# A change to a kernel

A Trainium2 kernel in raw Bass. Each change is traced through the code before it is run; then its result is given, and at the end why.

## The inputs

From the reference program:

~~~python
D_MODEL = 1024
BATCH = 1
SEQ = 1024
DEPTH = 2
CTX_LEN = 256
GRID_W = 64
NORM_EPS = 1e-6
N_MOD = 6
MIX_WIDTH = D_MODEL
SC_WIDTH = MIX_WIDTH // 2
SC_CONV = 3
SC_PAD_LEFT = 1
GLA_HEADS = 4
GLA_VALUE = MIX_WIDTH // 2
GLA_DV = GLA_VALUE // GLA_HEADS
GLA_DK = GLA_DV // 2
GLA_KEY = GLA_HEADS * GLA_DK
GLA_RANK = 16
GLA_TAU = 16.0
GLA_CHUNK = 64
EVEN_SIZES = (SC_WIDTH, SC_WIDTH, SC_WIDTH, GLA_KEY, GLA_VALUE)
EVEN_KV_SIZES = (GLA_KEY, GLA_VALUE, GLA_RANK, GLA_RANK)
EVEN_KV_START = 3 * SC_WIDTH + GLA_KEY + GLA_VALUE
EVEN_IN = EVEN_KV_START + GLA_KEY + GLA_VALUE + 2 * GLA_RANK
EVEN_OUT = SC_WIDTH + GLA_VALUE
LRU_WIDTH = MIX_WIDTH // 2
LRU_HEADS = 4
LRU_HEAD_DIM = LRU_WIDTH // LRU_HEADS
LRU_CONV = 4
LRU_PAD_LEFT = 2
LRU_C = 8.0
SG_WIDTH = MIX_WIDTH // 2
SG_GROUPS = 4
SG_GROUP_DIM = SG_WIDTH // SG_GROUPS
SG_CHUNK = 128
ODD_SIZES = (LRU_WIDTH, LRU_WIDTH, SG_WIDTH, SG_WIDTH)
ODD_IN = 2 * LRU_WIDTH + 2 * SG_WIDTH
N_EXPERTS = 16
~~~

The reference program's inputs, by name, type and shape:

~~~text
x: float32 [1, 1024, 1024]
c: float32 [1, 1024]
ctx: float32 [1, 256, 1024]
c_ctx: float32 [1024]
ada_w: float32 [2, 1024, 6144]
ada_b: float32 [2, 6144]
norm_mix_g: float32 [2, 1024]
norm_ffn_g: float32 [2, 1024]
norm_final_g: float32 [1024]
ev_w_in: float32 [1, 1024, 3104]
ev_conv_w: float32 [1, 3, 512]
ev_conv_b: float32 [1, 512]
ev_decay_up: float32 [1, 2, 16, 256]
ev_decay_b: float32 [1, 2, 256]
ev_norm_g: float32 [1, 512]
ev_w_out: float32 [1, 1024, 1024]
od_w_in: float32 [1, 1024, 2048]
od_conv_w: float32 [1, 4, 512]
od_conv_b: float32 [1, 512]
od_gate_a_w: float32 [1, 2, 4, 128, 128]
od_gate_a_b: float32 [1, 2, 512]
od_gate_x_w: float32 [1, 2, 4, 128, 128]
od_gate_x_b: float32 [1, 2, 512]
od_lambda: float32 [1, 2, 512]
od_sg_norm_g: float32 [1, 512]
od_sg_w: float32 [1, 4, 128, 128]
od_sg_b: float32 [1, 4, 128]
od_w_out: float32 [1, 1024, 1024]
moe_router: float32 [2, 1024, 16]
moe_w_gate: float32 [2, 16, 1024, 1024]
moe_w_up: float32 [2, 16, 1024, 1024]
moe_w_down: float32 [2, 16, 1024, 1024]
~~~

## The kernel

This version passes the check below. Parts that the changes do not touch are left out, as marked.

~~~python
from contextlib import ExitStack
import concourse.bass as bass
from concourse import mybir
F32 = mybir.dt.float32
F32R = mybir.dt.float32r
U32 = mybir.dt.uint32
ALU = mybir.AluOpType
ACT = mybir.ActivationFunctionType
AXX = mybir.AxisListType.X
P = 128
D = 1024
KC = D // P
TL = 8
TC = 2
NT = TL + TC
T = NT * P
LAT = TL * P
CTX = TC * P
BANK = 512
# ... lines 20 to 22 left out
CHUNK = 64
# ... lines 24 to 28 left out
NE = 16
# ... lines 30 to 36 left out
VEC = {}
# ... lines 38 to 44 left out
def build(nc, I, out, upto=99, dbg=None):
    ctx = ExitStack()
    with ctx:
        def sem(name):
            return ctx.enter_context(nc.semaphore(name))
        def sb(name, words, dt=F32):
            return ctx.enter_context(nc.sbuf_tensor(name, [P, words], dt))
# ... lines 52 to 55 left out
        ident = sb("ident", P)
        ones = sb("ones", P)
        vcol = sb("vcol", P)
        adab = sb("adab", 96)
        silc = sb("silc", 16)
        modc = sb("modc", 192)
        scg = sb("scg", 64)
        bc, bc_r = sb_twice("bc", 4 * D)
        maskf = bc[:, 0:P]
        maskb = bc[:, P:2 * P]
        chunk0 = bc[:, 256:256 + T]
        lrT = bc[:, 1536:1536 + T]
# ... lines 68 to 74 stand in the diff
        lruc = sb("lruc", 24)
        epsc = sb("epsc", 1)
# ... lines 77 to 83 stand in the diff
        sm = sb("sm", 4 * NE)
        R_H, R_Hr = sb_twice("R_H", KC * T)
        R_C, R_Cr = sb_twice("R_C", KC * T)
        vrow, adab_row = R_C[:, 0:P], R_C[:, P:2 * P]
        R_M, R_Mr = sb_twice("R_M", 15360)
        R_W, R_Wr = sb_twice("R_W", 11264)
        hT = R_H[:, :].rearrange("p (k t) -> p k t", k=KC)
        cat = R_C[:, :].rearrange("p (k t) -> p k t", k=KC)
        vtok = R_M[:, 0:NT * 512].rearrange("p (t n) -> p t n", t=NT)
        kT = R_M[:, 5120:7680].rearrange("p (c t) -> p c t", c=2)
        qT = R_M[:, 7680:10240].rearrange("p (c t) -> p c t", c=2)
        BX = R_M[:, 10240:15360].rearrange("p (c t) -> p c t", c=4)
        ring = [R_W[:, UNIT * s:UNIT * (s + 1)] for s in range(WS)]
        TMP = [R_W[:, 6144 + T * i:6144 + T * (i + 1)] for i in range(4)]
# ... lines 98 to 103 stand in the diff
        TST = R_H[:, 9728:10240].rearrange("p (r b e) -> p r b e", r=2, b=2)
        SQ = [R_W[:, 8192 + 512 * i:8192 + 512 * (i + 1)] for i in range(2)]
        RS = [R_W[:, 9216 + 512 * i:9216 + 512 * (i + 1)] for i in range(2)]
        XC = R_M[:, 0:5120].rearrange("p (c t) -> p c t", c=4)
        HL = R_M[:, 5120:9216].rearrange("p (c t) -> p c t", c=4)
        vln = R_M[:, 9216:13312].rearrange("p (t n) -> p t n", t=TL)
        sgw = R_M[:, 13312:13824].rearrange("p (g n) -> p g n", g=4)
        sgwT = R_M[:, 13824:14336].rearrange("p (g n) -> p g n", g=4)
        sgb = R_M[:, 14848:15360].rearrange("p (g n) -> p g n", g=4)
# ... lines 113 to 130 left out
        tkv = R_C[:, 9472:9600]
        tki = R_C[:, 9600:9728].bitcast(U32)
        tmo = R_C[:, 8448:9472]
# ... lines 134 to 139 stand in the diff
        xres = nc.dram_tensor("xres", [T, D], F32).ap()
        xnd = nc.dram_tensor("xnd", [T, D], F32).ap()
        x_rows = I["x"].rearrange("b t d -> (b t) d")
        c_rows = I["ctx"].rearrange("b t d -> (b t) d")
        def tok_tile(src_lat, src_ctx, t):
            return src_lat[t * P:(t + 1) * P, :] if t < TL else src_ctx[(t - TL) * P:(t - TL + 1) * P, :]
        ev_in = I["ev_w_in"].rearrange("l (k p) n -> (l p) k n", p=P)
        od_in = I["od_w_in"].rearrange("l (k p) n -> (l p) k n", p=P)
        def ada_unit(l, g, k):
            return ("ada", l, g, k), I["ada_w"][l, k * P:(k + 1) * P, g * 2048:(g + 1) * 2048]
# ... lines 150 to 192 left out
        before = [max([j for j in range(i) if slot_of[j] == slot_of[i]], default=None) for i in range(len(stream))]
# ... lines 194 to 201 left out
        fill = [[("v", 0), ("v", 1), ("v", 2)], [("v", 3), ("v", 4), ("v", 5)], [("v", 6), ("v", 7), ("gb", 0)],
# ... lines 203 to 206 left out
        jobs = even_jobs + odd_jobs
        n_even_jobs = len(even_jobs)
        emptied = {"act": [0], "dve": [0]}
# ... lines 210 to 213 left out
        norm0 = {"mix0": 0, "ffn0": NT, "mix1": 2 * NT, "ffn1": 3 * NT, "final": 3 * NT + TL}
        def sems(names):
            return [sem(n) for n in names.split()]
        s_const, s_zero, s_small = sems("s_const s_zero s_small")
        s_load = [sem(f"s_load{i}") for i in range(WS)]
        s_used, s_vt, s_vc, s_silc = sems("s_used s_vt s_vc s_silc")
        s_adlr, s_adlt, s_adlc = sems("s_adlr s_adlt s_adlc")
        s_adar, s_adat, s_adac, s_scg = sems("s_adar s_adat s_adac s_scg")
        s_diag, s_bcp, s_bc = sems("s_diag s_bcp s_bc")
        s_dv, s_ac, s_po = sems("s_dv s_ac s_po")
        s_xl = sems("s_xl0 s_xl1")
        s_ss, s_sq, s_xn, s_tp, s_hd, s_ha = sems("s_ss s_sq s_xn s_tp s_hd s_ha")
        s_job, s_ja, s_jd, s_vm, s_ve = sems("s_job s_ja s_jd s_vm s_ve")
        s_dx, s_dl, s_eb, s_qk = sems("s_dx s_dl s_eb s_qk")
        s_kt, s_kc, s_up, s_tst, s_sin = sems("s_kt s_kc s_up s_tst s_sin")
        s_at, s_am, s_o, s_osq, s_ms, s_rs, s_of = sems("s_at s_am s_o s_osq s_ms s_rs s_of")
        s_wo = sems("s_wo0 s_wo1")
        s_y, s_x1, s_ob = sems("s_y s_x1 s_ob")
        s_dsc, s_cv, s_sw, s_cat, s_sge, s_lru = sems("s_dsc s_cv s_sw s_cat s_sge s_lru")
        s_el = [sem(f"s_el{i}") for i in range(8)]
        s_hi, s_lo, s_mm, s_txh, s_txl = sems("s_hi s_lo s_mm s_txh s_txl")
        s_gd, s_gdc, s_gi, s_gic, s_si, s_sic = sems("s_gd s_gdc s_gi s_gic s_si s_sic")
        s_tx, s_txd, s_txa, s_sil, s_hid, s_hidc = sems("s_tx s_txd s_txa s_sil s_hid s_hidc")
        s_c1, s_c2, s_c3, s_c4, s_c5, s_c6, s_c7 = sems("s_c1 s_c2 s_c3 s_c4 s_c5 s_c6 s_c7")
# ... lines 238 to 244 stand in the diff
        class Chain:
            def __init__(self, eng, s):
# ... lines 247 to 251 left out
            def do(self, ins):
                self.eng.wait_ge(self.s, self.mark(ins))
        N_CONST = 5
        small = [("c", I["c"], 8), ("c_ctx", I["c_ctx"], 8), ("mix_g", I["norm_mix_g"], 16),
                 ("ffn_g", I["norm_ffn_g"], 16), ("ev_conv_w", I["ev_conv_w"], 12), ("ev_conv_b", I["ev_conv_b"], 4),
                 ("decay_b", I["ev_decay_b"], 4), ("ev_norm_g", I["ev_norm_g"], 4),
                 ("od_conv_w", I["od_conv_w"], 16), ("od_conv_b", I["od_conv_b"], 4),
                 ("gate_a_b", I["od_gate_a_b"], 8), ("gate_x_b", I["od_gate_x_b"], 8), ("lam", I["od_lambda"], 8),
                 ("sg_norm_g", I["od_sg_norm_g"], 4)]
        N_SMALL = len(small) + 1
        DONE_SMALL = 16 * N_SMALL
        def flat(ap):
# ... lines 264 to 272 stand in the diff
        locals_sems = {}
        block = ctx.enter_context(nc.Block())
        used_when, n_ada, n_job = [], 0, 0
        unit_jobs = {}
        for i, (key, _) in enumerate(stream):
# ... lines 278 to 280 left out
            elif key[0] in ("v0", "v1"):
                used_when.append((s_vm, NT))
# ... lines 283 to 325 left out
        def act_late_ada(act):
            act.wait_ge(s_y, NT)
            for a in LATE:
# ... lines 329 to 333 left out
                nc.scalar.copy(late_cols[a - 4], ps[:, 7 - 2 * (a - 4), :]).then_inc(s_adlc, 1)
# ... lines 335 to 343 left out
        def banks_free(pe, j):
            if j >= 2:
                if emptied["act"][j - 1]:
                    pe.wait_ge(s_ja, emptied["act"][j - 1])
                if emptied["dve"][j - 1]:
                    pe.wait_ge(s_jd, emptied["dve"][j - 1])
        def job(pe, j, i, half):
# ... lines 351 to 360 left out
            ins.then_inc(s_job, 1)
        def v_tile(pe, t, unit):
# ... lines 363 to 365 left out
            for k in range(KC):
                ins = pe.matmul(out_, hT[:, k, t * P:(t + 1) * P], v2[:, k, :, :],
# ... lines 368 to 374 stand in the diff
            pe.wait_ge(s_silc, 2)
            for i in range(8):
# ... lines 377 to 380 left out
        def pe_even(pe):
# ... lines 382 to 388 left out
            ins.then_inc(s_job, 1)
# ... lines 390 to 393 left out
            for pd in range(4):
# ... lines 395 to 398 left out
                ins.then_inc(s_job, 1)
# ... lines 400 to 417 left out
                    job(pe, *at)
                    j += 1
# ... lines 420 to 425 stand in the diff
                    n = 5 * p + g
                    if p == 0 and g == 0:
                        pe.wait_ge(s_ja, emptied["act"][n_even_jobs])
                        pe.wait_ge(s_jd, emptied["dve"][n_even_jobs])
                    if n >= 2:
                        pe.wait_ge(s_kc, n - 1)
                    for q in range(4):
                        t, r = 2 * g + q // 2, q % 2
                        ins = pe.transpose(ps[:, n % 2, q * P:(q + 1) * P], BX[:, 2 * r + p, t * P:(t + 1) * P],
                                           ident[:, :])
# ... lines 436 to 486 left out
                def means(g):
# ... lines 488 to 491 left out
                    pe.matmul(ps[:, n % 2, :], ones[:, :], SQ[n % 2], start=True, stop=True).then_inc(s_ms, 1)
# ... lines 493 to 497 left out
                        means(g - 1)
                    outputs(g)
# ... lines 500 to 518 stand in the diff
            pe.wait_ge(s_wo[1], 16 * (l + 1))
            if l == 0:
                pe.wait_ge(s_of, 10)
# ... lines 522 to 528 stand in the diff
                    if i >= 2:
                        pe.wait_ge(s_x1, r0 + i - 1)
                    for c in range(2):
                        for k in range(KC):
                            ins = pe.matmul(ps[:, 4 + 2 * (i % 2) + c, :], src[:, k, i * P:(i + 1) * P],
                                            wout[:, k, c * BANK:(c + 1) * BANK], start=(k == 0), stop=(k == KC - 1))
# ... lines 535 to 549 left out
                if i >= 3:
# ... lines 551 to 554 left out
                    pe.transpose(ps[0:NE, 3, 0:P], sm[:, 32 * (t % 2):32 * (t % 2) + NE], ident[:, :]).then_inc(s_aft, 1)
# ... lines 556 to 560 left out
            pe.transpose(ps[:, 3, 0:ne], tkf[0:ne, :], ident[0:ne, 0:ne]).then_inc(s_tkt, 1)
        def act_root(act, n):
            b = n % 2
            act.wait_ge(s_ss, n + 1)
            nc.scalar.activation(st[:, 4 * b + 1:4 * b + 2], st[:, 4 * b:4 * b + 1], ACT.Sqrt,
                                 bias=epsc[:, 0:1], scale=1.0 / D).then_inc(s_sq, 1)
# ... lines 567 to 586 left out
        def dve_norm(dve, own, n):
            b = n % 2
            dve.wait_ge(s_sq, n + 1)
# ... lines 590 to 592 left out
            nc.vector.tensor_scalar(normed(n), XB[b], st[:, 4 * b + 2:4 * b + 3], None, ALU.mult).then_inc(s_xn, 1)
# ... lines 594 to 602 left out
        def dve_ada_columns(dve, a):
# ... lines 604 to 610 left out
            m3 = modc[:, :].rearrange("p (m w) -> p m w", w=2)
# ... lines 612 to 618 left out
            if g in (0, 2):
                w_, blk, v0 = (0, 8, VEC["mix_g"]) if g == 0 else (1, 32, VEC["ffn_g"])
# ... lines 621 to 628 left out
        def act_even_job(act, own, j):
            kind, b, n, who = jobs[j]
            act.wait_ge(s_job, j + 1)
# ... lines 632 to 644 left out
            ins.then_inc(s_ja, 1)
        def act_decay(act, own, pd):
            t = TMP[2 + pd % 2]
            act.wait_ge(s_dx, pd + 1)
            own.do(nc.scalar.activation(t, t, ACT.Exp, scale=-1.0))
            nc.scalar.activation(t, t, ACT.Ln, bias=1.0).then_inc(s_dl, 1)
        def dve_decay_in(dve, pd):
            j = job_at[("dec", pd, False)]
            dve.wait_ge(s_job, j + 1)
            nc.vector.tensor_scalar(BX[:, pd, :], wide(j % 2, T), vcol[:, VEC["decay_b"] + pd:VEC["decay_b"] + pd + 1],
                                    None, ALU.add).then_inc(s_jd, 1)
            dve.wait_ge(s_jd, emptied["dve"][j + 1])
            nc.vector.scalar_tensor_tensor(out=TMP[2 + pd % 2], in0=BX[:, pd, :], scalar=-1.0, in1=BX[:, pd, :],
                                           op0=ALU.mult, op1=ALU.max).then_inc(s_dx, 1)
        def dve_decay_out(dve, own, pd):
            t, x = TMP[2 + pd % 2], BX[:, pd, :]
            dve.wait_ge(s_dl, pd + 1)
            own.do(nc.vector.scalar_tensor_tensor(out=t, in0=x, scalar=0.0, in1=t, op0=ALU.min, op1=ALU.subtract))
            if pd < 2:
                ins = nc.vector.tensor_tensor_scan(x, chunk0[:, :], t, 0.0, ALU.mult, ALU.add)
            else:
                ins = nc.vector.tensor_tensor_scan(BX[:, pd, ::-1], chunk0[:, :], t[:, ::-1], 0.0, ALU.mult, ALU.add)
            ins.then_inc(s_dsc, 1)
        def dve_even_job(dve, own, j):
            kind, b, n, who = jobs[j]
            dve.wait_ge(s_job, j + 1)
# ... lines 671 to 676 left out
            dve.wait_ge(s_ja, emptied["act"][job_at[("cg", b, False)] + 1])
            nc.vector.tensor_tensor(p, p, w, ALU.mult).then_inc(s_jd, 1)
            dve.wait_ge(s_jd, emptied["dve"][j + 1])
# ... lines 680 to 706 left out
        def dve_decayed(dve, own, p):
            dve.wait_ge(s_eb, p + 1)
            if p == 0:
                dve.wait_ge(s_ja, emptied["act"][n_even_jobs])
# ... lines 711 to 718 left out
        def act_gla(act, own):
            act_exps(act, 0)
            act_exps(act, 1)
            for p in range(2):
# ... lines 723 to 727 left out
                for s in range(NCH - 1):
                    n = NCH * p + s
                    for r in range(2):
# ... lines 731 to 733 left out
                        nc.scalar.activation(SIN[:, r, c1, :], TST[:, r, s % 2, :], ACT.Copy,
                                             scale=dec[:, i:i + 1]).then_inc(s_sin, 1)
                def squares(g):
# ... lines 737 to 742 left out
                    nc.scalar.activation(SQ[n % 2].rearrange("p (h t) -> p h t", h=2), ps[:, 6:8, 0:256],
                                         ACT.Square).then_inc(s_osq, 1)
                def reciprocal_roots(g):
# ... lines 746 to 750 left out
                    nc.scalar.activation(RS[n % 2], RS[n % 2], ACT.Exp, scale=-0.5).then_inc(s_rs, 1)
# ... lines 752 to 756 left out
        def dve_gla(dve, own):
            dve_decayed(dve, own, 0)
            dve_decayed(dve, own, 1)
            dve.wait_ge(s_job, n_even_jobs)
# ... lines 761 to 815 left out
                    gated(g)
                scaled(4)
# ... lines 818 to 836 stand in the diff
            dve.wait_ge(s_bc, 4 if l == 0 else 6)
            ne = 48 if l == 0 else NE
            if l == 0:
                dve.wait_ge(s_o, 10)
            own.do(nc.vector.memset(affT[0:ne, :], -1.0))
            for i in range(nt + 3):
                if i < nt:
# ... lines 844 to 846 left out
                    row = 0 if i < TL else 1
                    own.do(nc.vector.tensor_tensor(y, y, bc[:, row * D:(row + 1) * D], ALU.mult))
                    dve.wait_ge(s_xl[n % 2], 16 * xl_count[n])
                    nc.vector.tensor_tensor(XB[n % 2], XB[n % 2], y, ALU.add).then_inc(s_x1, 1)
                if 1 <= i <= nt:
                    dve_blocks(dve, n0 + i - 1, l, 1, i - 1, 0)
                if 2 <= i <= nt + 1:
# ... lines 854 to 856 left out
                    nc.vector.tensor_scalar(st[:, b + 1:b + 2], st[:, b:b + 1], -1.0, None, ALU.mult).then_inc(s_mx, 1)
# ... lines 858 to 877 left out
            nc.vector.tensor_copy(tkf[0:ne, :], tki[0:ne, :]).then_inc(s_tk, 1)
# ... lines 879 to 886 left out
        def act_wout(act, own, l):
            nt, n0, r0 = (NT, norm0["ffn0"], 0) if l == 0 else (TL, norm0["ffn1"], NT)
            act_gates(act, l)
            for i in range(nt + 3):
# ... lines 891 to 899 left out
                if 2 <= i <= nt + 1:
# ... lines 901 to 904 left out
                    nc.scalar.activation(sm[:, s0:s0 + NE], ps[:, 2, 0:NE], ACT.Exp, bias=st[:, b + 1:b + 2],
                                         accum_out=st[:, b + 2:b + 3]).then_inc(s_ex, 1)
            if l == 0:
                act_late_ada(act)
        def sp_wout(sp, l):
            nt, n0, r0 = (NT, norm0["ffn0"], 0) if l == 0 else (TL, norm0["ffn1"], NT)
            w = (I["ev_w_out"] if l == 0 else I["od_w_out"]).rearrange("l (k p) n -> (l p) k n", p=P)
            if l == 0:
                sp.wait_ge(s_job, n_even_jobs)
# ... lines 914 to 918 left out
            else:
                sp.wait_ge(s_job, len(jobs))
                sp.wait_ge(s_vm, NT + TL)
# ... lines 922 to 925 left out
            if l == 1:
                sp.wait_ge(s_sge, TL)
            for i in range(nt + 1):
                if i < nt:
                    n = n0 + i
                    if i >= 2:
                        sp.wait_ge(s_xst[n % 2], 16 * xst_count[n - 2])
# ... lines 933 to 935 left out
                    sp.dma_start(XB[n % 2], tok_tile(sl, sc_, i)).then_inc(s_xl[n % 2], 16)
                if i >= 1:
                    t, n = i - 1, n0 + i - 1
                    sp.wait_ge(s_x1, r0 + t + 1)
                    sp.dma_start(xres[t * P:(t + 1) * P, :], XB[n % 2]).then_inc(s_xst[n % 2], 16)
                    sp.wait_ge(s_xn, n + 1)
                    sp.dma_start(xnd[t * P:(t + 1) * P, :], XN).then_inc(s_nst, 16)
                if 1 <= i <= 7:
                    load_first_unit(sp, l, i - 1)
                if i == 0:
                    sp.dma_start(router[:, :].rearrange("p (k e) -> p k e", e=NE),
                                 I["moe_router"][l].rearrange("(k p) e -> p k e", p=P)).then_inc(s_rt, 16)
        def act_square(act, n):
# ... lines 949 to 951 left out
            nc.scalar.activation(squares, XB[n % 2], ACT.Square, accum_out=st[:, 4 * (n % 2):4 * (n % 2) + 1]).then_inc(s_ss, 1)
# ... lines 953 to 983 left out
        def sp_moe(sp, l):
# ... lines 985 to 987 left out
            def load(m, e, e2, odd):
                u, slot = first_unit(l, m, e, odd)
                for j in range(4):
                    if isinstance(u, int) and u + j < 12 * NE * l + 7:
                        continue
                    if isinstance(u, int) and u + j == 12 * NE * l + 7:
                        sp.wait_ge(s_lg, NT if l == 0 else NT + TL)
# ... lines 995 to 997 left out
                        else:
                            sp.wait_ge(s_lo, u + j - 7)
# ... lines 1000 to 1005 stand in the diff
            moe_steps(sp, step)
            load(2, NE - 1, NE // 2 - 1, 1)
        def pe_moe(pe, l):
            n0 = NE * l
            C = CAPC if l == 0 else 0
            def unit(m, e, e2, odd, j, full, lo, hi, bank, cbank, context_free=lambda: None):
# ... lines 1012 to 1022 left out
                if C:
                    w = raw[slot + j].rearrange("p (k n) -> p k n", k=2)
                    context_free()
                    for kk in range(2):
                        for c in range(2):
                            q = 2 * kk + c
                            ins = pe.matmul(ps[32 * q:32 * q + C, cbank, :], full[:, 2 * j + kk, P:P + C],
                                            w[:, kk, c * BANK:(c + 1) * BANK], start=(j == 0), stop=(j == 3))
                ins.then_inc(s_mm, 1)
            def token_columns(n):
                pe.wait_ge(s_gd, (n + 1) * 16)
                for k in range(KC):
# ... lines 1035 to 1041 stand in the diff
                ins.then_inc(s_tx, 1)
            def down(e, e2, odd, gate_read):
                pe.wait_ge(s_thd, n0 + e + 1)
                for j in range(4):
                    unit(2, e, e2, odd, j, hidT, hidlo, hidh, 4, 6, gate_read if j == 0 else lambda: None)
            def step(e2, odd):
# ... lines 1048 to 1080 left out
                    down(*matrix_order(e2, odd, l)[2][1:], gate_read)
                pe.wait_ge(s_hid, n + 1)
                for k in range(KC):
# ... lines 1084 to 1090 stand in the diff
                                           ident[0:2 * C, 0:2 * C])
                ins.then_inc(s_th, 1)
            if l == 0:
# ... lines 1094 to 1101 left out
        def act_moe(act, l):
            n0 = NE * l
            C = CAPC if l == 0 else 0
            def high(m, e, e2, odd, j):
# ... lines 1106 to 1109 left out
                nc.scalar.copy(whi[j], raw[slot + j]).then_inc(s_hi, 1)
            def token_columns(n, par):
                x = xT[par]
                act.wait_ge(s_tx, n + 1)
                for k in range(KC // 2, KC):
                    sc_, sh_ = columns(l, 1, k, 0)
                    ins = nc.scalar.activation(x[:, k, 0:P], ps[:, 5, (k % 4) * P:(k % 4 + 1) * P], ACT.Identity,
                                               bias=sh_, scale=sc_)
                ins.then_inc(s_txa, 1)
            def token_high(n, par):
                act.wait_ge(s_txa, n + 1)
                act.wait_ge(s_txd, n + 1)
                nc.scalar.copy(xhi[par], xT[par][:, :, 0:P]).then_inc(s_txh, 1)
# ... lines 1123 to 1130 left out
            def step(e2, odd):
# ... lines 1132 to 1149 left out
                if C:
                    if not first:
                        act.wait_ge(s_hidc, n)
                    nc.scalar.copy(tmc[0:2 * C, :], ps[64:128, 6, :]).then_inc(s_c1, 1)
# ... lines 1154 to 1162 left out
                if C:
                    act.wait_ge(s_mm, units_done(l, 1, e))
                    nc.scalar.copy(tmc[0:2 * C, :], ps[64:128, 7, :]).then_inc(s_c4, 1)
# ... lines 1166 to 1172 left out
                nc.scalar.copy(hidh, ps[:, 2:4, :].rearrange("p b (k t) -> p (b k) t", k=4)).then_inc(s_tha, 1)
            if l == 0:
                act.wait_ge(s_xst[0], 16 * (NT // 2))
            else:
                act.wait_ge(s_xst[0], 16 * (NT // 2 + TL // 2))
            if l == 0:
                act.wait_ge(s_used, 6 * KC)
            act.wait_ge(s_lg, NT if l == 0 else NT + TL)
# ... lines 1181 to 1188 left out
        def dve_moe(dve, l):
            n0 = NE * l
            C = CAPC if l == 0 else 0
            def low(m, e, e2, odd, j):
                u, slot = first_unit(l, m, e, odd)
                dve.wait_ge(s_hi, u + j + 1)
                nc.vector.tensor_tensor(wlo[j], raw[slot + j], whi[j], ALU.subtract).then_inc(s_lo, 1)
# ... lines 1196 to 1211 left out
            def result(e):
# ... lines 1213 to 1221 left out
                if not first:
                    dve.wait_ge(s_sc, n * 16)
# ... lines 1224 to 1281 left out
            if l == 0:
                dve.wait_ge(s_xst[1], 16 * (NT // 2))
                dve.wait_ge(s_nst, 16 * NT)
# ... lines 1285 to 1294 stand in the diff
        def pool_moe(pool, l):
            n0 = NE * l
# ... lines 1297 to 1316 left out
            def scatter(count, first):
                n, e = count - 1, count - 1 - n0
                pool.wait_ge(s_eo, count)
                if not first:
                    pool.wait_ge(s_sc, n * 16)
# ... lines 1322 to 1328 left out
                pool.indirect_dma_start(out=xres, out_offset=bass.IndirectOffsetOnAxis(ap=gidx[:, 2:3], axis=0),
                                        in_=eout, in_offset=None, compute_op=ALU.add).then_inc(s_sc, 16)
# ... lines 1331 to 1337 left out
            pool.wait_ge(s_nst, 16 * (NT if l == 0 else NT + TL))
            for b in range(2):
                pool.wait_ge(s_xst[b], 16 * (NT // 2 if l == 0 else NT // 2 + TL // 2))
# ... lines 1341 to 1347 left out
                scatter(count - 3, False)
            scatter(n0 + NE - 2, False)
# ... lines 1350 to 1385 stand in the diff
            for t in range(NT):
                norm_transposes(pe, n0 + t, 2 * (t % 2), n0 + t - 2 if t >= 2 else None)
            pe.wait_ge(s_gw, 64)
            for g in range(4):
                ins = pe.transpose(ps[:, 7, g * P:(g + 1) * P], sgw[:, g, :], ident[:, :])
# ... lines 1391 to 1394 left out
            for kind, b in odd_order:
                if kind in ("ga", "gx"):
# ... lines 1397 to 1403 left out
                    ins.then_inc(s_job, 1)
# ... lines 1405 to 1416 left out
            pe.wait_ge(s_vn, TL)
# ... lines 1418 to 1425 left out
        def act_odd(act, own):
            n0 = norm0["mix1"]
            for t in range(NT + 1):
                if t < NT:
                    n = n0 + t
                    act.wait_ge(s_xl[n % 2], 16 * xl_count[n])
# ... lines 1432 to 1436 left out
            nc.scalar.copy(sgwT.rearrange("p g n -> p (g n)"), ps[:, 7, :]).then_inc(s_sgc, 1)
            j = n_even_jobs
            for kind, b in odd_order:
                if kind == "v":
                    act.wait_ge(s_vm, NT + b + 1)
                    nc.scalar.activation(vln[:, b, :], ps[:, 6 + b % 2, :], ACT.Gelu_apprx_tanh).then_inc(s_vg, 1)
                    for i, (a, z) in groups.items():
                        if b == z - 1:
                            act.wait_ge(s_vs, i + 1)
                            nc.scalar.activation(vsd[:, a:z], vmv[:, :].rearrange("p (t m) -> p t m", m=2)[:, a:z, 1],
                                                 ACT.Sqrt, bias=epsc[:, 0:1]).then_inc(s_vq, 1)
                    continue
                act.wait_ge(s_job, j + 1)
                w = wide(j % 2, jobs[j][2])
                if kind == "xb":
                    nc.scalar.copy(TMP[b], w).then_inc(s_ja, 1)
                elif kind in ("gb", "u"):
                    nc.scalar.activation(cat1[:, b + (4 if kind == "u" else 0), :], w, ACT.Gelu_apprx_tanh).then_inc(s_ja, 1)
                else:
# ... lines 1456 to 1462 left out
                    nc.scalar.activation(TMP[x], w, ACT.Sigmoid, bias=vcol[:, v0:v0 + 1]).then_inc(s_ja, 1)
                    if x:
                        m = 4 * d + c
                        act.wait_ge(s_ja, emptied["act"][j + 1])
                        act.wait_ge(s_lc, 1)
                        nc.scalar.activation(TMP[2], TMP[0], ACT.Tanh, scale=lruc[:, m:m + 1])
                        nc.scalar.activation(TMP[0], TMP[0], ACT.Exp, scale=lruc[:, 16 + m:17 + m]).then_inc(s_le, 1)
                        act.wait_ge(s_lv, b + 1)
                        nc.scalar.activation(TMP[2], TMP[2], ACT.Sqrt).then_inc(s_lq, 1)
                j += 1
        def dve_odd(dve, own):
# ... lines 1474 to 1480 left out
            for kind, b in odd_order:
# ... lines 1482 to 1497 left out
                if kind == "xb":
                    dve.wait_ge(s_ja, emptied["act"][j + 1])
# ... lines 1500 to 1515 left out
                elif kind == "gx":
                    c, d = b // 2, b % 2
                    dve.wait_ge(s_ja, emptied["act"][j + 1])
# ... lines 1519 to 1542 left out
            dve.wait_ge(s_ja, emptied["act"][len(jobs)])
# ... lines 1544 to 1546 left out
            for t in range(TL):
# ... lines 1548 to 1553 left out
                own.do(ins)
                o = cat1[:, 4:8, t * P:(t + 1) * P]
                nc.vector.tensor_tensor(o, o, ps[:, 6 + t % 2, :].rearrange("p (g t) -> p g t", g=4),
                                        ALU.mult).then_inc(s_sge, 1)
        @block.gpsimd
# ... lines 1559 to 1571 stand in the diff
                                      pattern=[[1, P]], channel_multiplier=-1))
            pool.affine_select(out=maskf[:, CHUNK:P], in_=maskf[:, CHUNK:P], compare_op=ALU.is_ge, fill=0.0,
                               base=-CHUNK, pattern=[[0, CHUNK]], channel_multiplier=1).then_inc(s_const, 1)
            own.do(pool.affine_select(out=maskb, in_=maskb, compare_op=ALU.is_ge, fill=0.0, base=0,
                                      pattern=[[-1, P]], channel_multiplier=1))
            pool.affine_select(out=maskb[:, 0:CHUNK], in_=maskb[:, 0:CHUNK], compare_op=ALU.is_ge, fill=0.0,
                               base=CHUNK - 1, pattern=[[0, CHUNK]], channel_multiplier=-1).then_inc(s_const, 1)
            pool.memset(chunk0[:, :].rearrange("p (c i) -> p c i", i=CHUNK)[:, :, 0:1], 0.0).then_inc(s_const, 1)
# ... lines 1580 to 1584 left out
        def _(sp):
            def load_unit(i):
                if before[i] is not None:
                    sp.wait_ge(*used_when[before[i]])
                dst = ring[slot_of[i]]
                if stream[i][0][0] != "ada":
                    dst = dst.rearrange("p (k n) -> p k n", k=KC)
                sp.dma_start(dst, stream[i][1]).then_inc(s_load[slot_of[i]], 16)
            def load_x(n, t, src_lat, src_ctx):
# ... lines 1594 to 1609 stand in the diff
                sp.dma_start(decup[RANK * d:RANK * (d + 1), 256 * d:256 * (d + 1)], I["ev_decay_up"][0, d]).then_inc(s_sw, 16)
            for t in range(2, NT):
                load_x(t, t, x_rows, c_rows)
            for i in range(8, n_even):
                load_unit(i)
            if upto >= 4:
                sp_wout(sp, 0)
            if upto >= 4:
                sp.wait_ge(s_y, NT)
                for i in range(n_even, n_late):
                    load_unit(i)
            if upto >= 5:
                sp_moe(sp, 0)
            if upto >= 6:
# ... lines 1624 to 1627 left out
                sp.wait_ge(s_sc, 16 * NE)
# ... lines 1629 to 1631 left out
                sp.dma_start(gatew[:, 0:8, :], I["od_gate_a_w"].rearrange("l d h i j -> i (l d h) j")).then_inc(s_gw, 16)
                sp.dma_start(gatew[:, 8:16, :], I["od_gate_x_w"].rearrange("l d h i j -> i (l d h) j")).then_inc(s_gw, 16)
                sp.dma_start(sgw, I["od_sg_w"].rearrange("l g i j -> i (l g) j")).then_inc(s_gw, 16)
                sp.dma_start(sgb, I["od_sg_b"].rearrange("l g i -> (l g) i").partition_broadcast(P)).then_inc(s_gw, 16)
# ... lines 1636 to 1663 left out
        def _(act):
# ... lines 1665 to 1671 left out
            nc.scalar.activation(lruc[:, 8:16], lruc[:, 8:16], ACT.Ln, bias=1.0).then_inc(s_l2, 1)
            act.wait_ge(s_const, 2)
            for t in range(NT + 1):
                if t < NT:
                    act.wait_ge(s_xl[t % 2], 16 * xl_count[t])
# ... lines 1677 to 1700 left out
        def _(dve):
# ... lines 1702 to 1723 left out
            if upto >= 3:
# ... lines 1725 to 1729 left out
                for t in range(NT):
                    dve.wait_ge(s_vm, t + 1)
# ... lines 1732 to 1768 left out
~~~

## The check

Each version is built for the chip and then run in the instruction-level simulator with its race detector on. The run must end, and the outputs must be finite and agree with the reference within bounds. A version can fail by a data race, a semaphore race, a deadlock, NaN or inf, wrong values, a read of memory that it has not written, or a refusal by the build. The simulator fills memory that was never written with NaN and refuses most reads of bytes that still belong to an earlier tile.

## Change 1, to the kernel above

~~~diff
--- before.py
+++ after.py
@@ -68,7 +68,7 @@
         decup = bc[:, 2816:3328]
         wlr = bc[:, 3328:3328 + KC * 2 * RANK]
         rowtmp = bc[:, 3584:4096]
-        diag = sb("diag", 2 * P)
+        tkf = sb("tkf", P)
         st = sb("st", 64)
         router = sb("router", KC * NE)
         dec = sb("dec", 4 * NCH)
@@ -77,7 +77,6 @@
         vst = sb("vst", 6 * TL)
         vmv = sb("vmv", 2 * TL)
         vsd = sb("vsd", 2 * TL)
-        tkf = diag[:, 0:P]
         gcolT = sb("gcolT", 48)
         icolT = sb("icolT", 48, U32)
         gidx = sb("gidx", 4, U32)
@@ -98,6 +97,7 @@
         wout = R_W[:, 0:8192].rearrange("p (k n) -> p k n", k=KC)
         XB = [R_W[:, 8192 + D * i:8192 + D * (i + 1)] for i in range(2)]
         XN = R_W[:, 10240:11264]
+        diag = [R_H[:, D * i:D * (i + 1)] for i in range(2)]
         ktok = R_H[:, 0:2560].rearrange("p (t r d) -> p t r d", t=NT, r=2)
         SIN = R_H[:, 2560:7680].rearrange("p (r c e) -> p r c e", r=2, c=NCH)
         attS = R_H[:, 7680:9728].rearrange("p (b r n) -> p b r n", b=2, r=2)
@@ -134,6 +134,7 @@
         late_rows = [R_C[:, 5888 + BANK * i:5888 + BANK * (i + 1)] for i in range(2)]
         late_cols = [R_C[:, 7424 + BANK * i:7424 + BANK * (i + 1)] for i in range(2)]
         sil, hid, eout = XB[0], XB[1], XN
+        FB = [R_M[:, D * t:D * (t + 1)] for t in range(TL)]
         ps = ctx.enter_context(nc.psum_tensor("ps", [P, 8, BANK], F32))
         def wide(s, n):
             return ps[:, 3 * s:3 * s + 3, :].rearrange("p b n -> p (b n)")[:, 0:n]
@@ -238,7 +239,8 @@
         s_th, s_thd, s_tha, s_eo, s_eoc, s_sc, s_scc = sems("s_th s_thd s_tha s_eo s_eoc s_sc s_scc")
         s_gw, s_sgt, s_sgc, s_xc, s_vg, s_vn, s_vs, s_vq = sems("s_gw s_sgt s_sgc s_xc s_vg s_vn s_vs s_vq")
         s_sg, s_lc, s_le, s_lv, s_lq, s_l1, s_l2 = sems("s_sg s_lc s_le s_lv s_lq s_l1 s_l2")
-        s_gf, s_fin = sems("s_gf s_fin")
+        s_gf, s_fin, s_out = sems("s_gf s_fin s_out")
+        s_xf = [sem(f"s_xf{i}") for i in range(TL)]
         s_xst, s_nst = sems("s_xst0 s_xst1"), sem("s_nst")
         s_lg, s_mx, s_ex, s_af, s_aft, s_afc = sems("s_lg s_mx s_ex s_af s_aft s_afc")
         s_tk, s_tkt, s_idx, s_rt = sems("s_tk s_tkt s_idx s_rt")
@@ -264,9 +266,9 @@
             names = "abcd"[:len(ap.shape)]
             return ap if len(names) == 1 else ap.rearrange(" ".join(names) + " -> (" + " ".join(names) + ")")
         xl_count, xst_count = {}, {}
-        for n in range(norm0["final"] + TL):
+        for n in range(norm0["final"]):
             xl_count[n] = n // 2 + 1
-        stored = [n for n in range(norm0["final"] + TL)
+        stored = [n for n in range(norm0["final"])
                   if norm0["ffn0"] <= n < norm0["mix1"] or n >= norm0["ffn1"]]
         for n in stored:
             xst_count[n] = sum(1 for m in stored if m <= n and m % 2 == n % 2)
@@ -368,7 +370,7 @@
                                 start=(k == 0), stop=(k == KC - 1))
             ins.then_inc(s_vm, 1)
         def pe_start(pe):
-            pe.wait_ge(s_const, N_CONST)
+            pe.wait_ge(s_const, 1)
             pe.wait_ge(s_small, DONE_SMALL)
             pe.transpose(ps[:, 7, 0:NVEC], vrow[0:NVEC, :], ident[0:NVEC, 0:NVEC])
             pe.transpose(ps[:, 7, P:P + 96], adab_row[0:96, :], ident[0:96, 0:96]).then_inc(s_vt, 1)
@@ -420,6 +422,7 @@
             assert j == n_even_jobs
         order = [[16, 17, 18, 19] + list(range(16)), [19, 18, 17, 16] + list(range(15, -1, -1))]
         def pe_gla(pe):
+            pe.wait_ge(s_const, N_CONST)
             for p in range(2):
                 pe.wait_ge(s_qk, p + 1)
                 for g in range(5):
@@ -500,19 +503,21 @@
                 means(4)
                 pe.wait_ge(s_of, 5 * (p + 1))
         def pe_gates_as_rows(pe, l):
-            for m in range(4 if l == 0 else 2):
-                n0 = (0 if l == 0 else 4) + m
-                for k in range(KC):
-                    n = n0 * KC + k
-                    pe.wait_ge(s_diag, n + 1)
-                    if k == 0 and n0 >= 1:
-                        pe.wait_ge(s_bc, n0)
-                    pe.matmul(ps[:, k // 4, (k % 4) * P:(k % 4 + 1) * P], ones[:, :],
-                              diag[:, (n % 2) * P:(n % 2 + 1) * P], start=True, stop=True).then_inc(s_bcp, 1)
+            for m in range(len(gate_rows(l))):
+                n = (0 if l == 0 else 4) + m
+                pe.wait_ge(s_diag, n + 1)
+                if n >= 2:
+                    pe.wait_ge(s_bc, n - 1)
+                for c in range(2):
+                    ins = pe.matmul(ps[:, 2 * (n % 2) + c, :], ones[:, :], diag[n % 2][:, c * BANK:(c + 1) * BANK],
+                                    start=True, stop=True)
+                ins.then_inc(s_bcp, 1)
         def pe_wout(pe, l):
             nt = NT if l == 0 else TL
             n0 = norm0["ffn0"] if l == 0 else norm0["ffn1"]
             r0 = 0 if l == 0 else NT
+            if l == 1:
+                pe.wait_ge(s_ja, emptied["act"][len(jobs)])
             pe_gates_as_rows(pe, l)
             pe.wait_ge(s_bc, 4 if l == 0 else 6)
             pe.wait_ge(s_wo[0], 16 * (l + 1))
@@ -522,7 +527,6 @@
             else:
                 pe.wait_ge(s_cat, 1)
                 pe.wait_ge(s_sge, TL)
-                pe.wait_ge(s_ja, emptied["act"][len(jobs)])
             src = cat if l == 0 else cat1
             for i in range(nt + 3):
                 if i < nt:
@@ -818,19 +822,24 @@
         def gate_rows(l):
             return [(0, 2, 0), (1, 2, 1), (2, 5, 0), (3, 5, 1)] if l == 0 else [(0, 2, 0), (2, 5, 0)]
         def dve_gates(dve, l):
+            if l == 1:
+                dve.wait_ge(s_job, len(jobs))
+                dve.wait_ge(s_vm, NT + TL)
+            m3 = modc[:, :].rearrange("p (m w) -> p m w", w=2)
             for m, (_, blk, w) in enumerate(gate_rows(l)):
-                for k in range(KC):
-                    n = ((0 if l == 0 else 4) + m) * KC + k
-                    if n >= 2:
-                        dve.wait_ge(s_bcp, n - 1)
-                    i = (l * 48 + blk * KC + k) * 2 + w
-                    nc.vector.tensor_scalar(diag[:, (n % 2) * P:(n % 2 + 1) * P], ident[:, :], modc[:, i:i + 1], None,
-                                            ALU.mult).then_inc(s_diag, 1)
+                n = (0 if l == 0 else 4) + m
+                if n >= 2:
+                    dve.wait_ge(s_bcp, n - 1)
+                gate = m3[:, l * 48 + blk * KC:l * 48 + (blk + 1) * KC, w]
+                nc.vector.tensor_tensor(diag[n % 2].rearrange("p (k n) -> p k n", k=KC),
+                                        ident[:, :].unsqueeze(1).broadcast_to([P, KC, P]),
+                                        gate.unsqueeze(2).broadcast_to([P, KC, P]), ALU.mult).then_inc(s_diag, 1)
         def act_gates(act, l):
             for m, (row, _, _) in enumerate(gate_rows(l)):
-                n0 = (0 if l == 0 else 4) + m
-                act.wait_ge(s_bcp, KC * (n0 + 1))
-                nc.scalar.copy(bc[:, row * D:(row + 1) * D], ps[:, 0:2, :].rearrange("p b n -> p (b n)")).then_inc(s_bc, 1)
+                n = (0 if l == 0 else 4) + m
+                act.wait_ge(s_bcp, n + 1)
+                nc.scalar.copy(bc[:, row * D:(row + 1) * D],
+                               ps[:, 2 * (n % 2):2 * (n % 2) + 2, :].rearrange("p b n -> p (b n)")).then_inc(s_bc, 1)
         def dve_wout(dve, own, l):
             nt, n0, r0 = (NT, norm0["ffn0"], 0) if l == 0 else (TL, norm0["ffn1"], NT)
             dve_gates(dve, l)
@@ -1000,6 +1009,8 @@
                     src = w[m][(n0 + e) * 4 + j] if isinstance(e, int) else \
                         w[m][bass.ds((n0 + e) * 4 + j, 1)].rearrange("a p k n -> p (a k) n")
                     sp.dma_start(raw[slot + j].rearrange("p (k n) -> p k n", k=2), src).then_inc(s_el[slot + j], 16)
+            if l == 1:
+                sp.dma_start(bc[:, 3 * D:4 * D], I["norm_final_g"].partition_broadcast(P)).then_inc(s_gf, 16)
             def step(e2, odd):
                 for m in matrix_order(e2, odd, l):
                     load(*m)
@@ -1035,7 +1046,7 @@
                     ins = pe.transpose(ps[:, 4 + k // 4, (k % 4) * P:(k % 4 + 1) * P], xg[:, k * P:(k + 1) * P],
                                        ident[:, :])
                 if C:
-                    pe.wait_ge(s_const, N_CONST)
+                    pe.wait_ge(s_const, 1)
                     pe.wait_ge(s_gdc, (n + 1) * 16)
                     for k in range(KC):
                         ins = pe.transpose(ps[:, 7, k * C:(k + 1) * C], xgc[0:C, k * P:(k + 1) * P], ident[0:C, 0:C])
@@ -1084,7 +1095,7 @@
                     ins = pe.transpose(ps[:, 2 + k // 4, (k % 4) * P:(k % 4 + 1) * P], hid[:, k * P:(k + 1) * P],
                                        ident[:, :])
                 if C:
-                    pe.wait_ge(s_const, N_CONST)
+                    pe.wait_ge(s_const, 1)
                     pe.wait_ge(s_hidc, n + 1)
                     for k in range(4):
                         ins = pe.transpose(ps[:, 7, k * 2 * C:(k + 1) * 2 * C], hidc[0:2 * C, k * P:(k + 1) * P],
@@ -1285,10 +1296,11 @@
             else:
                 dve.wait_ge(s_xst[1], 16 * (NT // 2 + TL // 2))
                 dve.wait_ge(s_nst, 16 * (NT + TL))
+            low(0, 0, 0, 0, 0)
+            low(0, 0, 0, 0, 1)
             token_columns(n0, 0)
-            for j in range(3):
-                low(0, 0, 0, 0, j)
             token_low(n0, 0)
+            low(0, 0, 0, 0, 2)
             moe_steps(dve, step)
             low(2, NE - 1, NE // 2 - 1, 1, 3)
             result(NE - 1)
@@ -1350,36 +1362,33 @@
             scatter(n0 + NE - 1, False)
             scatter(n0 + NE, False)
         def sp_final(sp):
-            n0 = norm0["final"]
             sp.wait_ge(s_sc, 16 * 2 * NE)
             sp.wait_ge(s_eo, 2 * NE)
-            sp.dma_start(bc[:, 0:D], I["norm_final_g"].partition_broadcast(P)).then_inc(s_gf, 16)
-            for t in range(TL + 1):
-                n = n0 + t
-                if t < TL:
-                    if t >= 2:
-                        sp.wait_ge(s_xst[n % 2], 16 * xst_count[n - 2])
-                    sp.dma_start(XB[n % 2], xres[t * P:(t + 1) * P, :]).then_inc(s_xl[n % 2], 16)
-                if t >= 1:
-                    m = n - 1
-                    sp.wait_ge(s_fin, t)
-                    sp.dma_start(out.rearrange("b t d -> (b t) d")[(t - 1) * P:t * P, :], XB[m % 2]).then_inc(s_xst[m % 2], 16)
+            for t in range(TL):
+                sp.dma_start(FB[t], xres[t * P:(t + 1) * P, :]).then_inc(s_xf[t], 16)
+            for t in range(TL):
+                sp.wait_ge(s_fin, t + 1)
+                sp.dma_start(out.rearrange("b t d -> (b t) d")[t * P:(t + 1) * P, :], FB[t]).then_inc(s_out, 16)
+            sp.wait_ge(s_out, 16 * TL)
             for b in range(2):
                 sp.wait_ge(s_xst[b], 16 * max(xst_count[n] for n in xst_count if n % 2 == b))
         def act_final(act):
+            n0 = norm0["final"]
+            act.wait_ge(s_sc, 16 * 2 * NE)
             for t in range(TL):
-                n = norm0["final"] + t
-                act.wait_ge(s_xl[n % 2], 16 * xl_count[n])
-                nc.scalar.activation(XN, XB[n % 2], ACT.Square, accum_out=st[:, 4 * (n % 2):4 * (n % 2) + 1]).then_inc(s_ss, 1)
-                act_root(act, n)
+                q = 32 + 4 * t
+                act.wait_ge(s_xf[t], 16)
+                nc.scalar.activation(XN, FB[t], ACT.Square, accum_out=st[:, q:q + 1]).then_inc(s_ss, 1)
+                act.wait_ge(s_ss, n0 + t + 1)
+                nc.scalar.activation(st[:, q + 1:q + 2], st[:, q:q + 1], ACT.Sqrt, bias=epsc[:, 0:1],
+                                     scale=1.0 / D).then_inc(s_sq, 1)
         def dve_final(dve, own):
             dve.wait_ge(s_gf, 16)
             for t in range(TL):
-                n = norm0["final"] + t
-                b = n % 2
-                dve.wait_ge(s_sq, n + 1)
-                own.do(nc.vector.reciprocal(st[:, 4 * b + 2:4 * b + 3], st[:, 4 * b + 1:4 * b + 2]))
-                nc.vector.scalar_tensor_tensor(out=XB[b], in0=XB[b], scalar=st[:, 4 * b + 2:4 * b + 3], in1=bc[:, 0:D],
+                q = 32 + 4 * t
+                dve.wait_ge(s_sq, norm0["final"] + t + 1)
+                own.do(nc.vector.reciprocal(st[:, q + 2:q + 3], st[:, q + 1:q + 2]))
+                nc.vector.scalar_tensor_tensor(out=FB[t], in0=FB[t], scalar=st[:, q + 2:q + 3], in1=bc[:, 3 * D:4 * D],
                                                op0=ALU.mult, op1=ALU.mult).then_inc(s_fin, 1)
         def pe_odd(pe):
             n0 = norm0["mix1"]
@@ -1559,13 +1568,13 @@
         def _(pool):
             own = Chain(pool, s_po)
             own.do(pool.memset(ident[:, :], 0.0))
+            pool.affine_select(out=ident[:, :], in_=ident[:, :], compare_op=ALU.not_equal, fill=1.0, base=0,
+                               pattern=[[-1, P]], channel_multiplier=1).then_inc(s_const, 1)
             pool.memset(decup[0:32, :], 0.0).then_inc(s_zero, 1)
             pool.memset(rowtmp, 0.0).then_inc(s_zero, 1)
             own.do(pool.memset(maskf[:, :], 1.0))
             own.do(pool.memset(maskb[:, :], 1.0))
             own.do(pool.memset(chunk0[:, :], 1.0))
-            pool.affine_select(out=ident[:, :], in_=ident[:, :], compare_op=ALU.not_equal, fill=1.0, base=0,
-                               pattern=[[-1, P]], channel_multiplier=1).then_inc(s_const, 1)
             pool.memset(epsc[:, :], EPS)
             pool.memset(ones[:, :], 1.0).then_inc(s_const, 1)
             own.do(pool.affine_select(out=maskf, in_=maskf, compare_op=ALU.is_ge, fill=0.0, base=0,
@@ -1594,16 +1603,16 @@
                 if n >= 2:
                     sp.wait_ge(s_xn, n - 1)
                 sp.dma_start(XB[n % 2], tok_tile(src_lat, src_ctx, t)).then_inc(s_xl[n % 2], 16)
+            for i in range(3):
+                load_unit(i)
             for name, src, rows in small:
                 sp.dma_start(vrow[VEC[name]:VEC[name] + rows, :],
                              flat(src).rearrange("(r n) -> r n", n=P)).then_inc(s_small, 16)
             sp.dma_start(adab_row[0:96, :], flat(I["ada_b"]).rearrange("(r n) -> r n", n=P)).then_inc(s_small, 16)
-            for i in range(3):
+            for i in range(3, 8):
                 load_unit(i)
             load_x(0, 0, x_rows, c_rows)
             load_x(1, 1, x_rows, c_rows)
-            for i in range(3, 8):
-                load_unit(i)
             sp.dma_start(wlr[:, :].rearrange("p (k n) -> p k n", k=KC), ev_in[:, :, E_LR:E_LR + 2 * RANK]).then_inc(s_sw, 16)
             sp.wait_ge(s_zero, 1)
             for d in range(2):
~~~

### Trace

1. Hunks in order:
- `diag` loses its own tensor. `tkf` gets 128 words, and `diag` becomes two 1024-word views of `R_H[0:2048]`.
- `FB`: eight 1024-word views of `R_M[0:8192]`.
- New semaphores `s_out` and `s_xf[0..7]`. `xl_count` and `xst_count` stop at `final`.
- `pe_start` waits `s_const` 1; `pe_gla` takes the `N_CONST` wait.
- Gate rows: one DVE instruction and two matmuls per row, with PSUM bank pairs 0-1 and 2-3. The `s_ja` wait moves ahead of the gates in layer 1.
- `norm_final_g` loads into `bc[3D:4D]` at the start of layer-1 MoE.
- Two MoE `s_const` waits drop to 1.
- DVE `low` calls move ahead of `token_columns`.
- The final norm uses `FB` and `st[32..62]`.
- Pool builds `ident` first.
- SP loads units 0-2 before the small vectors and units 3-7 before x tiles 0 and 1.

2. Space. `diag` took 256 words and `tkf` takes 128; every other new name is a view. Usage falls. `FB[7]` ends at 8192 of 15360, and `st` is reached at 32+28+2 = 62 of 64. This closes.

3. Gate counts, layer 0, n = 0..3. DVE writes `diag[0]`, then `diag[1]`. For n=2 it waits `s_bcp` ≥ 1, so row 0's matmuls have read `diag[0]`; for n=3 it waits 2. PE waits `s_diag` n+1, and `s_bc` 1 and 2 for n=2 and 3, which free banks 0-1 and 2-3. ACT waits `s_bcp` n+1. The increment sits on the second matmul, and the Trainium skill's TensorE page says matmuls complete in program order. In layer 1, n=4 needs `s_bc` 3 and `s_bcp` 3; n=5 needs 4 and 4. All were reached in layer 0, so there is no cycle.

4. Gate operands. `gate` is `m3[:, l*48+blk*8 : +8, w]`, step 2, the same words as the old index `(l*48+blk*KC+k)*2+w`. The output is `[P,8,128]`, and both inputs are SBUF from partition 0. Column k*128+n sums over p to gate[n] of block k. A moving width of 512 fp32 fills one bank exactly, and `means` already multiplies `ones` by a 512-wide fp32 operand. Values match.

5. Does DVE overwrite `ktok` in layer 0 while PE reads it? `dve_gates` precedes `dve.wait_ge(s_o, 10)`. DVE first finishes `dve_gla`, ending in `scaled(4)`, whose body is left out. The roots in `RS` are posted on `s_rs` after ACT has group 4's means, and PE issues those after its outputs, so a scaling that waits for its roots also follows the state updates reading `ktok`. PE itself waits `s_of` 10 before the gates, which frees banks 2-3. This closes as far as printed.

6. Layer 1: `R_H` holds all of `hT`. The new `s_job len(jobs)` and `s_vm NT+TL` waits cover every printed kind of PE read of it. Banks 0-3 were job banks: `dve_odd` waits `s_ja emptied["act"][len(jobs)]`, DVE's own reads precede its `s_diag`, and PE takes the ACT wait again. Later loads into MoE slots follow `s_x1`, and DVE posts that only after `s_bc` 4 or 6. No overwrite survives.

7. `tkf`: DVE's `tensor_copy` writes it, with `s_tk` to PE's transpose, under the same name. Only its storage moved. Closed.

8. Who relied on `pe_start` waiting for all five constants? Pool posts ident (1), ones (2), maskf, maskb, chunk0 (5). `ident` is chained through `own.do`, so 1 means ident. ACT's `s_const` 2 still covers `epsc`, whose memset precedes `ones`. `ones` in `means` and the gates, and the masks used on PE attention products, follow the new wait in `pe_gla`.

9. `chunk0` differs: `dve_decay_out` scans with it before `pe_gla`. Its printed waits are `s_dl`, from ACT, from `s_dx`, from PE jobs; none carries 5 any longer. If DVE leaned on PE's old wait, Pool's chunk0 memset and the scan become unordered. Whether the DVE block waits on `s_const` itself lies in left-out lines 1702-1729. In practice Pool's few memsets finish far earlier, but a race detector goes by ordering. This stays open, without a printed fault.

10. SP start. Units 0-2 need no earlier slot with three 2048-word slots. Unit 3 waits for the use of unit 0: PE needs `s_small`, issued before it, and `s_silc` 2. The eight iterations of `pe_start` consume units 0-7, so x tiles are not needed for these loads unless silc is made after the norm loop. The printed ACT lines put `lruc`, derived from vcol, ahead of the x loop, which agrees with silc being early. No printed cycle.

11. DVE MoE order is now low 0, low 1, columns, token_low, low 2. `low` waits `s_hi`; ACT's `token_high` waits `s_txd`. If ACT ran `token_high` before high 0 and 1, the two would block each other. ACT's prologue (1181-1188) is left out; the new order fits highs 0 and 1 coming first. For overwriting, DVE has already consumed PE's last routing transpose and waited the stores, and `s_hi` carries ACT's own waits. Only the unseen order remains.

12. `bc[3D:4D]`: layer-1 gates fill rows 0 and 2 only. Layer-0 readers of row 3 precede DVE's layer-1 `s_x1`, which SP waited for. DVE reads the vector after `s_gf` 16. Closed.

13. Final. SP waits `s_sc` 16*2*NE and `s_eo` 2*NE before writing `FB`; the last result follows all expert matmuls, so `R_M` users are finished. ACT's own `s_sc` wait protects `XN`, which is `eout`, from the scatter still reading it. Each tile has its own `s_xf`, heeding the DMA page's warning about shared counts in flight. `s_ss` and `s_sq` continue at n0+t+1. DVE waits `s_sq`, then chains the reciprocal. SP stores after `s_fin` t+1 and drains `s_out` at 128. The final `s_xst` maxima come from layer 1's stores. Closed.

14. Forecast. The printed lines hold together. The riskiest accesses are diag over `R_H`, closed by `s_job`/`s_vm` and the GLA chain, and chunk0, dependent on an unseen wait. A race over chunk0 ranks ahead of a MoE-prologue deadlock as the residual danger; neither is shown, so a pass is the likelier result.

Verdict before the run: it passes the check (chance of passing: 66 in 100).

### Result

The version failed with a data race.

~~~text
RaceCondition: Single-core race (core 0)
READ(bc) without proper synchronization with prior op WRITE(bc) which is Pool instruction #19, but this READ is only synchronized with Pool instructions through #14.
Prior Instruction I-73 :  PL Memset out=[dt.float32@bc_set+256:[[4096, 128], [64, 20]]] mode=Const constant=0  update:S[s_const]++1
Current Instruction I-9151 : DVE TensorScalarPtr wait:S[s_dv]>=13 out=[dt.float32@R_M_set+10240:[[15360, 128], [1, 1280]]] in=[dt.float32@bc_set+256:[[4096, 128], [1, 1280]], 0, dt.float32@R_W_set+8704:[[11264, 128], [1, 1280]]] op0=AluOpType.mult reverse0=False op1=AluOpType.add reverse1=False apply_transpose=False is_tensor_scalar_addr=False is_scalar_tensor_tensor=True is_tensor_tensor_scan=True negate_second_output=False  update:S[s_dsc]++1
~~~

## Trying a fix

Step 9 found it. Pool #19 is the `chunk0` memset, the fifth `s_const` increment; DVE's `tensor_tensor_scan` in `dve_decay_out` is synchronized only through Pool #14, the `ones` memset, which ACT's `s_const` 2 covers, since `pe_start` no longer waits for all five. DVE needs its own `N_CONST` wait before scanning.

~~~diff
--- before.py
+++ after.py
@@ -663,4 +663,5 @@
         def dve_decay_out(dve, own, pd):
             t, x = TMP[2 + pd % 2], BX[:, pd, :]
+            dve.wait_ge(s_const, N_CONST)
             dve.wait_ge(s_dl, pd + 1)
             own.do(nc.vector.scalar_tensor_tensor(out=t, in0=x, scalar=0.0, in1=t, op0=ALU.min, op1=ALU.subtract))
~~~

The wait orders every scan after Pool's memset, because that memset carries the fifth `s_const` increment. Printed Pool setup waits only on its own chain before posting it, so no cycle appears, and PE's early start stays. The remaining risk is a later fault that the race hid: the `diag` views over `R_H`, the reordered MoE prologue on DVE, or the `FB` tiles. Each rests partly on left-out lines, so a pass is likely but not certain. Chance of passing: 80 in 100.

The patched version passed the check.

The run confirms that the added wait orders the scans after Pool's memset; the patched version was not run on a chip. It cures the fault and gives up no part of the change: PE still starts at `s_const` 1. The wait is repeated for each `pd`; once the first has passed, the later ones order nothing new. The printed code shows no other place to mend.

## Why change 1 failed

The deciding rule comes from the message: a read must be synchronized with the prior write to the same bytes. Before the change PE held all its work behind `pe.wait_ge(s_const, N_CONST)` in `pe_start`, so each later `s_job` also carried the fifth increment to DVE. The Trainium skill's overview calls unsynchronised access by independent engines a real hazard. Stale `chunk0` values would stop the chunk resets; whether a chip ever reads them was not tested.

The trace in hindsight. Step 9 found the pair and left it: "This stays open, without a printed fault." It rightly set aside the argument that Pool finishes far earlier, since "a race detector goes by ordering", but then rested the missing order on a possible unseen wait. Step 14 forecast a pass on the ground that "The printed lines hold together", which is false for `chunk0`. Only a left-out wait could have excused the fault: on the printed lines no path carries 5 to the scan, so a data race was the forecast to make.

Step 8 checked `ident`, `epsc`, `ones` and the masks, but handed `chunk0` on to an open step.

Step 11 named a possible deadlock in the MoE prologue as a second danger. The patched version keeps that order of `low` and `token_columns`, and it ended, so the check does not show that fault.

To carry over. When a wait on one engine is lowered or moved later, list every buffer the old count covered and follow each reader that had its order only through the old wait: on the same engine, and on the other engines that received it through that engine's later semaphores. An order that rests on one side being early counts as none.
